# A change to a kernel

A Trainium2 kernel in raw Bass. Each change is traced through the code before it is run; then its result is given, and at the end why.

## The inputs

From the reference program:

~~~python
D_MODEL = 1024
BATCH = 1
SEQ = 1024
DEPTH = 1
DEC_BATCH = 8
DEC_SEQ = 8
PAST_LEN = 8192
PAGE_SIZE = 128
MIX_WIDTH = D_MODEL
WIDTH_A = MIX_WIDTH // 2
WIDTH_B = MIX_WIDTH - WIDTH_A
CHUNK = 128
HEADS_A = 8
HEAD_DIM_A = WIDTH_A // HEADS_A
POOL_WINDOWS = (2, 4, 8, 16)
POOL_GROUPS = len(POOL_WINDOWS)
POOL_GROUP_DIM = WIDTH_B // POOL_GROUPS
POOL_HIST = max(POOL_WINDOWS) - 1
PROJ_WIDTH = 2 * WIDTH_A + WIDTH_B
N_MEM = 256
X_HEADS = 4
X_HEAD_DIM = D_MODEL // X_HEADS
N_EXPERT_GROUPS = 4
EXPERTS_PER_GROUP = 4
N_EXPERTS = N_EXPERT_GROUPS * EXPERTS_PER_GROUP
TOP_K_INNER = 2
D_EXPERT = D_MODEL // 4
EPS = 1e-6
kernel_name = "hymba_gmlp_pool_hmoe_step"
~~~

The reference program's inputs, by name, type and shape:

~~~text
x_prompt: float32 [1, 1024, 1024]
x_sample: float32 [8, 8, 1024]
cache_mem_k: float32 [1, 8, 256, 4, 256]
cache_mem_v: float32 [1, 8, 256, 4, 256]
state_pool: float32 [1, 8, 15, 512]
mem_prompt: float32 [1, 256, 1024]
g_mix: float32 [1, 1024]
w_in: float32 [1, 1024, 1536]
g_v: float32 [1, 512]
w_s: float32 [1, 8, 128, 128]
b_s: float32 [1, 8, 128]
w_pool: float32 [1, 4, 128, 128]
s_pool: float32 [1, 512]
w_out: float32 [1, 1024, 1024]
g_mem: float32 [1024]
g_xattn: float32 [1, 1024]
w_xq: float32 [1, 1024, 1024]
w_xk: float32 [1, 1024, 1024]
w_xv: float32 [1, 1024, 1024]
w_xo: float32 [1, 1024, 1024]
g_ffn: float32 [1, 1024]
w_group: float32 [1, 1024, 4]
b_group: float32 [1, 4]
w_router: float32 [1, 1024, 16]
b_router: float32 [1, 16]
w_gate: float32 [1, 16, 1024, 256]
w_up: float32 [1, 16, 1024, 256]
w_down: float32 [1, 16, 256, 1024]
g_final: float32 [1024]
~~~

## The kernel

This version passes the check below. Parts that the changes do not touch are left out, as marked.

~~~python
from contextlib import ExitStack
import numpy as np
import concourse.bass as bass
from concourse import mybir
F32 = mybir.dt.float32
I32 = mybir.dt.int32
BF16 = mybir.dt.bfloat16
F32R = mybir.dt.float32r
ALU = mybir.AluOpType
ACT = mybir.ActivationFunctionType
AX_X = mybir.AxisListType.X
ds = bass.ds
P = 128
D = 1024
KC = D // P
SEQ = 1024
NB, NL = 8, 8
ROWS_S = NB * NL
NT = SEQ // P + 1
TS = NT - 1
WA = 512
HA, DHA = 8, 64
# ... lines 23 to 26 left out
MC = NM // P
# ... lines 28 to 42 left out
NLP = P // 4
# ... lines 44 to 87 left out
def bcast(ap, n):
    return ap.rearrange("p (a o) -> p a o", o=1).to_broadcast([ap.shape[0], ap.shape[1], n])
def bcast4(ap, n):
    return ap.rearrange("p a (b o) -> p a b o", o=1).to_broadcast([ap.shape[0], ap.shape[1], ap.shape[2], n])
def front_stage(nc, io, keep, base, x1_dram, kt_dram, vt_dram):
    sem = Sems(nc, keep["all"], "f")
    def at(n, s, kb, d=F32):
        return nc.alloc_sbuf_tensor_at("f_" + n, s, d, offset=base + int(kb * KB))
    ps, ident, nhalf, gcol = keep["ps"], keep["ident"], keep["nhalf"], keep["gcol"]
# ... lines 97 to 103 left out
    W = 160
    xin = at("xin", [P, 3, D], W)
    hTh = at("hTh", [P, KC, P], W + 12, F32R)
    xT, hTl = ([at(f"{n}{i}", [P, KC, P], W + (16, 52)[i], d) for i in range(2)] for n, d in (("xT", F32), ("hTl", F32R)))
    cTh, cTl = at("cTh", [P, KC, P], W + 20, F32R), at("cTl", [P, KC, P], W + 24, F32R)
    z = [at(f"z{i}", [P, WA], W + 28 + 2 * i) for i in range(2)]
    u, v = at("u", [P, WA], W + 32), at("v", [P, WA], W + 34)
    poolT = at("poolT", [P, WA], W + 36)
    wsT = at("wsT", [P, HA, P], W + 38)
    wsTs = at("wsTs", [ROWS_S, HA, ROWS_S], W + 42)
    band, bandp = at("band", [P, NG, P], W + 44), at("bandp", [P, NG, P], W + 46)
# ... lines 115 to 121 stand in the diff
    mTh = [cTh, at("mTh", [P, KC, P], W + 38, F32R)]
    mTl = [cTl, at("mTl", [P, KC, P], W + 42, F32R)]
    nat = [[z[0], u], [v, poolT]]
    kT = [at(f"kT{m}", [P, KC, P], W + 4 + 4 * m) for m in range(MC)]
# ... lines 126 to 129 left out
    c_ld, m_ld, wk0_ld, win_ld = sem("c_ld"), sem("m_ld", MC), sem("wk0_ld", 2), sem("win_ld", 3)
    rg_ld, x_ld, mix_ld, band_ld = sem("rg_ld", 2), sem("x_ld", 3), sem("mix_ld"), sem("band_ld")
    rhi_ok, rlo_ok, whi_ok, wlo_ok = (sem(n) for n in ("rhi_ok", "rlo_ok", "whi_ok", "wlo_ok"))
# ... lines 133 to 148 stand in the diff
        def load_x(s):
            sp.dma_start(xin[:, s % 3, :], io["x"][ORD[s] * P:(ORD[s] + 1) * P, :]).then_inc(x_ld[s % 3], 16)
        def load_xT(s):
# ... lines 152 to 163 left out
        sp.dma_start(gcol[:, :], io["gcol"]).then_inc(c_ld, 16)
# ... lines 165 to 173 left out
        load_win(0)
        load_x(0)
        load_win(1)
# ... lines 177 to 183 stand in the diff
        sp.wait_ge(sq_ok, MC)
        load_xT(1)
        sp.wait_ge(kv_ps, 4)
        sp.dma_start(flat(rg_raw[1]), rg_src[4]).then_inc(rg_ld[1], 16)
        store_k(1)
        for m in range(MC):
            sp.wait_ge(kT_ok, m + 1)
            sp.dma_start(kt_dram[:, :, m * P:(m + 1) * P], kT[m][:, :, :]).then_inc(kT_st, 16)
# ... lines 192 to 197 left out
        for m in range(MC):
            sp.wait_ge(vT_ok, m + 1)
            sp.dma_start(vt_dram[:, :, m * P:(m + 1) * P], kT[m][:, :, :]).then_inc(kT_st, 16)
        store_v(1)
        sp.wait_ge(kT_st, 16 * 2 * MC)
# ... lines 203 to 205 left out
        sp.dma_start(io["pool_s"][:, 0:HIST - NL, :], io["state"][:, NL:HIST, :]).then_inc(k_st, 16)
        for s in range(1, NT + 1):
            if s == 1:
# ... lines 209 to 219 stand in the diff
            sp.wait_ge(x1_ok, 2 * s)
            sp.dma_start(x1_dram[ORD[s - 1] * P:(ORD[s - 1] + 1) * P, :], xin[:, (s - 1) % 3, :]).then_inc(
                x1_st[(s - 1) % 3], 16)
            if s + 2 < NT:
                sp.wait_ge(u_ps, s + 1)
                load_xT(s + 2)
                sp.wait_ge(x1_st[(s - 1) % 3], 16 * ((s - 1) // 3 + 1))
                load_x(s + 2)
        for b in range(3):
            sp.wait_ge(x1_st[b], 16 * len(range(b, NT, 3)))
# ... lines 230 to 232 left out
        sp.wait_ge(cv_st, 16 * 2)
        sp.wait_ge(smp_st, 16 * 2)
    def pool_program(pool):
        pool.memset(ident[:, :], 0.0).then_inc(const_ok, 1)
# ... lines 237 to 240 left out
        def rms(c, n, width, ok):
            pool.tensor_scalar(st[:, c + 1:c + 2], st[:, c:c + 1], 1.0 / width, EPS, ALU.mult, ALU.add).then_inc(ok, 1)
# ... lines 243 to 247 left out
        def x_rms(s):
            pool.wait_ge(sq_ok, MC + s + 1)
            if s >= 2:
                pool.wait_ge(vg_ok, s - 1)
                pool.wait_ge(z_ok, s - 1)
                pool.wait_ge(u_ok, s - 1)
# ... lines 254 to 256 left out
        pool.affine_select(out=wsTs[:, :, :], in_=wsTs[:, :, :], compare_op=ALU.is_ge, fill=0.0, base=0,
                           pattern=[[0, HA], [1, ROWS_S]], channel_multiplier=-1).then_inc(const_ok, 1)
        pool.tensor_tensor(w_pool[:, :, :].rearrange("p g n -> p (g n)"), w_pool[:, :, :].rearrange("p g n -> p (g n)"),
                           mixed[:, :], ALU.mult).then_inc(const_ok, 1)
        pool.affine_select(out=wsT[:, :, :], in_=wsT[:, :, :], compare_op=ALU.is_ge, fill=0.0, base=0,
                           pattern=[[0, HA], [1, P]], channel_multiplier=-1).then_inc(const_ok, 1)
        for s in range(NT):
# ... lines 264 to 269 left out
            if s == TS or s == 0:
                pool.wait_ge(v_ok, s + 1)
                dst = io["chunk_v_p"] if s else io["chunk_v_s"]
                pool.dma_start(dst, v[0:P if s else ROWS_S, :]).then_inc(cv_st, 16)
# ... lines 274 to 276 left out
                else:
                    pool.dma_start(io["pool_s"][:, HIST - NL:HIST, :], z[0][0:ROWS_S, :]).then_inc(smp_st, 16)
    def act_program(act, start_attention):
        def hi_slab(n, quarters=range(4)):
            raw, hi, _ = PLACE[n]
            for q in quarters:
# ... lines 283 to 286 left out
                act.copy(hi[:, 2 * q:2 * q + 2, :], raw[:, 2 * q:2 * q + 2, :]).then_inc(rhi_ok, 1)
        def hi_win(i):
            act.wait_ge(c_ld, 16)
# ... lines 290 to 293 left out
        def hi_mem(m, chunks=range(KC)):
            act.wait_ge(c_ld, 16)
# ... lines 296 to 307 left out
        def square(s):
            act.wait_ge(x_ld[s % 3], x_in(s))
            act.wait_ge(sq_ok, MC + s)
            if s == 1:
                act.wait_ge(kT_ok, MC)
            if s >= 2:
                act.wait_ge(r_ok, 2 * (MC + s) - 2)
            act.activation(squares, xin[:, s % 3, :], ACT.Square,
                           accum_out=st[:, 8 + 4 * (s % 2):9 + 4 * (s % 2)]).then_inc(sq_ok, 1)
        def hi_hT(s):
            act.wait_ge(x_ld[s % 3], x_in(s))
            if s:
                act.wait_ge(u_ps, s)
            act.copy(hTh[:, :, :], xT[s % 2][:, :, :]).then_inc(hTh_ok, 1)
# ... lines 322 to 350 left out
        for s in range(NT + 1):
            if s == NT:
                start_attention(act)
            if s >= 1:
                act.wait_ge(pool_ps, s)
                if s == 1:
                    act.wait_ge(v_st[1], 16 * MC)
                else:
                    act.wait_ge(y_ps, s - 1)
                act.copy(poolT[:, :], ps[:, 6, :]).then_inc(poolT_ok, 1)
            if s < NT:
                act.wait_ge(v_ps, s + 1)
# ... lines 363 to 366 left out
                else:
                    act.wait_ge(mix_ps, s)
                if s == 1:
                    act.wait_ge(cv_st, 16)
# ... lines 371 to 376 left out
                if s + 1 < NT:
                    square(s + 1)
            if s >= 1:
                act.wait_ge(y_ps, s)
# ... lines 381 to 388 stand in the diff
                    act.wait_ge(v_st[1], 16 * MC)
                act.activation(u[:, :], ps[:, 2, :], ACT.Gelu_apprx_tanh, scale=xr(s)).then_inc(u_ok, 1)
                if s + 1 < NT:
                    hi_hT(s + 1)
                if s == 0:
                    hi_slab(5)
    def dve_program(dve, start_attention):
# ... lines 396 to 413 left out
        def lo_hT(s):
            dve.wait_ge(hTh_ok, 2 * KC + s + 1)
            dve.tensor_tensor(hTl[s % 2][:, :, :], xT[s % 2][:, :, :], hTh[:, :, :].bitcast(F32),
                              ALU.subtract).then_inc(hT_ok, 1)
        dve.wait_ge(c_ld, 16)
# ... lines 419 to 432 left out
        for m in range(MC):
            dve.wait_ge(vT_ps, m + 1)
            dve.wait_ge(kT_st, 16 * MC)
# ... lines 436 to 439 left out
        for s in range(NT + 1):
            if s == NT:
                start_attention(dve)
            if s >= 1:
# ... lines 444 to 456 stand in the diff
                dve.scalar_tensor_tensor(out=v[:, :], in0=v[:, :], scalar=st[:, 18:19], in1=gv[:, :],
                                         op0=ALU.mult, op1=ALU.mult).then_inc(v_ok, 1)
            if s >= 1:
                dve.wait_ge(yh_ok, s)
# ... lines 461 to 467 stand in the diff
                if s >= 1:
                    dve.wait_ge(pool_ps, s)
                else:
# ... lines 471 to 475 left out
                if s + 1 < NT:
                    lo_hT(s + 1)
                if s == 0:
                    lo_slab(5)
            if s >= 1:
                for h in range(2):
                    dve.wait_ge(out_ps, 2 * (s - 1) + h + 1)
                    half = xin[:, (s - 1) % 3, h * 512:(h + 1) * 512]
                    dve.tensor_tensor(half, half, ps[:, 7 if h == 0 else 5, :], ALU.add).then_inc(x1_ok, 1)
    def pe_program(pe, start_attention):
# ... lines 486 to 500 left out
        def project(s, i, bank, done):
            for c in range(KC):
                if s == 0:
                    pe.wait_ge(wlo_ok, KC * i + c + 1)
                pe.matmul(ps[:, bank, :], hTh[:, c, :], win_h[i][:, c, :], start=(c == 0), stop=False)
# ... lines 506 to 520 stand in the diff
            for g in range(NG):
                cols = slice(g * P, (g + 1) * P)
                last = pe.matmul(ps[:, 6, cols], z[s % 2][:, cols], band[:, g, :], start=True, stop=(s == 1))
                if s != 1:
                    last = pe.matmul(ps[:, 6, cols], z[(s + 1) % 2][:, cols], bandp[:, g, :], start=False, stop=True)
            last.then_inc(pool_ps, 1)
            pe.wait_ge(v_ok, s + 1)
# ... lines 528 to 536 stand in the diff
            if s == 0:
                pe.wait_ge(const_ok, 3 + 2)
            for g in range(NG):
# ... lines 540 to 549 stand in the diff
                if h == 0 and s >= 1:
                    pe.wait_ge(x1_ok, 2 * s - 1)
                if s == 0:
                    pe.wait_ge(rlo_ok, 4 * (5 + h))
                hi, lo = PLACE[4 + h][1:]
                last = split_product(pe, ps[:, 7 if h == 0 else 5, :],
                                     [((cTh[:, c, :], cTl[:, c, :]), (hi[:, c, :], lo[:, c, :])) for c in range(KC)])
                last.then_inc(out_ps, 1)
# ... lines 558 to 563 left out
        for m in range(MC):
            if m:
                pe.wait_ge(kT_ok, m)
            for c in range(KC):
                last = pe.transpose(ps[:, c // 4, c % 4 * P:(c % 4 + 1) * P],
                                    nat[m][c // 4][:, c % 4 * P:(c % 4 + 1) * P], ident[:, :])
            last.then_inc(kT_ps, 1)
        slab(3)
        for m in range(MC):
            pe.wait_ge(nat_ok, 7 + m)
            for c in range(KC):
                last = pe.transpose(ps[:, 6 - 2 * m + c // 4, c % 4 * P:(c % 4 + 1) * P],
                                    nat[m][c // 4][:, c % 4 * P:(c % 4 + 1) * P], ident[:, :])
            last.then_inc(vT_ps, 1)
        for s in range(NT + 1):
# ... lines 579 to 584 stand in the diff
                if s == 0:
                    pe.wait_ge(nat_ok, 8)
                else:
                    pe.wait_ge(vsq_ok, s)
                project(s, 0, 3, v_ps)
# ... lines 590 to 593 left out
            if s < NT:
                if s >= 1:
                    pe.wait_ge(z_ok, s)
                else:
# ... lines 598 to 608 stand in the diff
    SCALE = float(XD) ** -0.5
    F = keep["front"]
    sem = Sems(nc, keep["all"], "t")
    def at(n, s, kb, d=F32):
        return nc.alloc_sbuf_tensor_at("t_" + n, s, d, offset=base + int(kb * KB))
    X, ps, ident, nhalf = (keep[n] for n in ("x", "ps", "ident", "nhalf"))
# ... lines 615 to 646 left out
    NF = 2 * KC
    turned = lambda b: ps[:, b:b + 2, :].rearrange("p b (c t) -> p (b c) t", t=P)
# ... lines 649 to 656 left out
    def sp_early(sp, part):
        if part == 0:
            sp.wait_ge(F["v_ps"], NT)
            for q in range(2):
                sp.dma_start(w_q[:, 4 * q:4 * q + 4, :], io["w_xq"][:, 4 * q:4 * q + 4, :]).then_inc(wq_ld, 16)
            sp.wait_ge(F["u_ps"], NT)
            sp.wait_ge(F["x1_st"][0], 16)
            for g in range(2):
                sp.dma_start(xS[g * ROWS_S:(g + 1) * ROWS_S, :], x1_dram[TS * P:TS * P + ROWS_S, :]).then_inc(xS_ld, 16)
            for q in range(2):
                sp.dma_start(wqT[:, 4 * q:4 * q + 4, :], io["w_xqT"][:, 4 * q:4 * q + 4, :]).then_inc(wqT_ld, 16)
            sp.wait_ge(F["kT_st"], 16 * 2 * MC)
            sp.dma_start(KT[:, :, :], kt_dram).then_inc(kt_ld, 16)
            for i in range(2):
                load_kv(sp, i)
# ... lines 672 to 680 stand in the diff
            for q in range(2):
                sp.dma_start(w_o[:, 4 * q:4 * q + 4, :], io["w_xo"][:, 4 * q:4 * q + 4, :]).then_inc(wo_ld, 16)
    keep["att"] = dict(sc_ps=sc_ps, out_ps=out_ps, tp_ps=tp_ps, x2_ok=x2_ok)
    def sp_program(sp):
# ... lines 685 to 698 left out
        sp.wait_ge(fold_ps, NF)
# ... lines 700 to 702 left out
    def pool_program(pool):
        pool.wait_ge(F["c_ld"], 16)
        pool.tensor_scalar(gxs[:, :], gx, SCALE, None, ALU.mult).then_inc(zero_ok, 1)
        pool.wait_ge(F["u_ps"], NT)
        pool.memset(qT[:, :, :, :], 0.0).then_inc(zero_ok, 1)
        for n in range(NT):
            pool.wait_ge(sq_ok, TH0 + n + 1)
            pool.tensor_scalar(st[:, 4 * n + 1:4 * n + 2], st[:, 4 * n:4 * n + 1], 1.0 / D, EPS, ALU.mult,
                               ALU.add).then_inc(r_ok, 1)
# ... lines 712 to 714 left out
            if n == 0:
                pool.wait_ge(r_ok, 2 * TH0 + 2)
                pool.wait_ge(F["out_ps"], 2 * NT)
                for g in range(2):
                    rows = slice(g * ROWS_S, (g + 1) * ROWS_S)
                    pool.wait_ge(zero_ok, 6 + 2 + g)
                    pool.tensor_copy(xS2[rows, :], xS[rows, g * 512:(g + 1) * 512]).then_inc(zero_ok, 1)
                pool.wait_ge(zero_ok, 6 + 4)
    def act_early(act):
        act.wait_ge(xS_ld, 32)
        act.wait_ge(sq_ok, TH0)
        act.activation(F["junk"][:, :], xS[:, :], ACT.Square, accum_out=st[:, 0:1]).then_inc(sq_ok, 1)
    def act_program(act, start_routing):
        def square(t):
            act.wait_ge(x_ld[0 if t < 3 else 1 if t < 7 else 2], (48, 64, 16)[0 if t < 3 else 1 if t < 7 else 2])
            act.wait_ge(sq_ok, TH0 + t + 1)
            act.activation(junk[t >= 2][:, :], X[:, t, :], ACT.Square, accum_out=st[:, 4 * t + 4:4 * t + 5]).then_inc(sq_ok, 1)
        def fold_hi(k):
            act.wait_ge(fold_ps, k + 1)
            if k < KC:
                if k == 0:
                    act.wait_ge(zero_ok, 6 + 1)
                act.activation(WKh[:, k, :], wide(fold_bank(k)), ACT.Identity, scale=gxs[:, k:k + 1]).then_inc(fh_ok, 1)
            else:
                if k == KC + 4:
                    act.wait_ge(zero_ok, 6 + 4)
                act.copy(VWh[k - KC][:, :], wide(fold_bank(k))).then_inc(fh_ok, 1)
        def exps(k, bank, out, scale):
            act.wait_ge(nb_ok, k + 1)
            c = XH * (k % 3)
            for h in range(XH):
                last = act.activation(out[:, h * NM:(h + 1) * NM], wide(bank)[:, h * NM:(h + 1) * NM], ACT.Exp,
                                      bias=sm[:, 1, c + h:c + h + 1], scale=scale,
                                      accum_out=sm[:, 2, c + h:c + h + 1])
            last.then_inc(exp_ok, 1)
        def sample_out(n):
            act.wait_ge(pv_ps, 2)
            act.copy(oS[:, n, :], wide(2 + 2 * n)).then_inc(oS_ok, 1)
        def hi_hT(t):
            act.wait_ge(th_ps, TR0 + t + 2)
            if t == 0:
                act.wait_ge(tp_ps, 2)
            elif t >= 2:
                act.wait_ge(sc_ps, 2 * (t - 1))
            act.copy(hTh[t % 2][:, :, :], turned(0)).then_inc(hTh_ok, 1)
# ... lines 760 to 762 left out
        for k in range(4):
            fold_hi(k)
        exps(0, 2, ES[:, 0, :], SCALE)
# ... lines 766 to 780 stand in the diff
        act.wait_ge(r_ok, 2 * TH0 + 4)
        exps(2, 2, E, st[:, 6:7])
        hi_hT(1)
        for t in range(TS + 1):
            if t >= 1:
                act.wait_ge(tp_ps, 2 + t)
                if t >= 2:
                    act.wait_ge(out_ps, 2 * (t - 1))
                act.copy(pTh[:, :, :], turned(4)).then_inc(pTh_ok, 1)
# ... lines 790 to 803 left out
    def dve_program(dve, scaled):
        def fold_lo(k):
            dve.wait_ge(fh_ok, k + 1)
            b = fold_bank(k)
            if k < KC:
                dve.scalar_tensor_tensor(out=WKl[:, k, :], in0=wide(b), scalar=gxs[:, k:k + 1],
                                         in1=WKh[:, k, :].bitcast(F32), op0=ALU.mult, op1=ALU.subtract).then_inc(fl_ok, 1)
            else:
                dve.tensor_tensor(VWl[k - KC][:, :], wide(b), VWh[k - KC][:, :].bitcast(F32), ALU.subtract).then_inc(
                    fl_ok, 1)
# ... lines 814 to 825 left out
        def normalise(k, out):
# ... lines 827 to 830 left out
            dve.tensor_tensor(by_head(out), by_head(out), bcast(sm[:, 0, c:c + XH], NM), ALU.mult).then_inc(p_ok, 1)
        def turned_p(n):
# ... lines 833 to 835 left out
            dve.tensor_copy(pS[:, n, :, :], turned(2 + 2 * n)).then_inc(pS_ok, 1)
        def turned_o(n):
            dve.wait_ge(oT_ps, n + 1)
            for b in range(4):
                own = (4 * n + b) * NL
                last = dve.tensor_copy(oT[:, :, own:own + NL], turned(2 + 2 * n)[:, :, b * QC:b * QC + NL])
            last.then_inc(oT_ok, 1)
        def lo_hT(t):
            dve.wait_ge(hTh_ok, HT0 + t + 1)
            dve.tensor_tensor(hTl[t % 2][:, :, :], turned(0), hTh[t % 2][:, :, :].bitcast(F32), ALU.subtract).then_inc(hT_ok, 1)
# ... lines 846 to 852 left out
        for k in range(4):
            fold_lo(k)
        maxima(0, 2, (ks_ps, 1))
        fold_lo(4)
        normalise(0, ES[:, 0, :])
        for k in range(5, 8):
            fold_lo(k)
        maxima(1, 4, (ks_ps, 2))
        fold_lo(8)
# ... lines 862 to 879 stand in the diff
        for g in range(2):
# ... lines 881 to 887 stand in the diff
                dve.tensor_tensor(pTl[:, :, :], turned(4), pTh[:, :, :].bitcast(F32), ALU.subtract).then_inc(pT_ok, 1)
            if 1 <= t < TS:
                maxima(2 + t, 2, (sc_ps, 2 * t + 2))
            if 1 <= t and t + 1 < TS:
                lo_hT(t + 1)
# ... lines 893 to 900 left out
            if t >= 1:
                for h in range(2):
# ... lines 903 to 905 left out
                    dve.wait_ge(out_ps, 2 * (t - 1) + h + 1)
                    x = X[:, t - 1, h * 512:(h + 1) * 512]
                    dve.tensor_tensor(x, x, ps[:, 6 + h, :], ALU.add).then_inc(x2_ok, 1)
# ... lines 909 to 924 left out
    def pe_program(pe, turn_scaled):
        def fold(k):
            b = fold_bank(k)
            if k == 0:
                pe.wait_ge(F["x1_ok"], 2 * NT)
                pe.wait_ge(wqT_ld, 32)
                pe.wait_ge(kt_ld, 16)
            elif k == 1:
                pe.wait_ge(qT_ok, 1)
            elif k == NF - 1:
                pe.wait_ge(hT_ok, HT0 + 1)
            else:
                pe.wait_ge(fl_ok, k - 1)
            if k < KC:
                for h in range(XH):
                    for d in range(DC):
                        last = pe.matmul(ps[:, b + h // 2, h % 2 * NM:(h % 2 + 1) * NM], wqT[:, DC * h + d, k * P:(k + 1) * P],
                                         KT[:, DC * h + d, :], start=(d == 0), stop=(d == DC - 1))
            else:
                j = k - KC
                h, m = j // MC, j % MC
                if j == 0:
                    pe.wait_ge(vt_ld, 16)
                    pe.wait_ge(wo_ld, 32)
                for n in range(2):
                    for d in range(DC):
                        last = pe.matmul(ps[:, b + n, :], VT[:, DC * h + d, m * P:(m + 1) * P],
                                         w_o[:, DC * h + d, n * 512:(n + 1) * 512], start=(d == 0), stop=(d == DC - 1))
            last.then_inc(fold_ps, 1)
# ... lines 954 to 964 left out
        def turn_p(n):
            pe.wait_ge(p_ok, n + 1)
            for j in range(KC):
                last = pe.transpose(ps[:, 2 + 2 * n + j // 4, j % 4 * P:(j % 4 + 1) * P], ES[:, n, j * P:(j + 1) * P],
                                    ident[:, :])
            last.then_inc(tp_ps, 1)
# ... lines 971 to 988 left out
        def turn(t):
            pe.wait_ge(x_ld[0 if t < 3 else 1 if t < 7 else 2], (48, 64, 16)[0 if t < 3 else 1 if t < 7 else 2])
            pe.wait_ge(hT_ok, HT0 + t) if t else pe.wait_ge(fl_ok, 14)
            for c in range(KC):
                last = pe.transpose(ps[:, c // 4, c % 4 * P:(c % 4 + 1) * P], X[:, t, c * P:(c + 1) * P], ident[:, :])
            last.then_inc(th_ps, 1)
# ... lines 995 to 1007 left out
        def out(t, n):
# ... lines 1009 to 1013 left out
            split_product(pe, ps[:, 6 + n, :], [((pTh[:, j, :], pTl[:, j, :]), (VWh[j][:, n * 512:(n + 1) * 512],
                                                                               VWl[j][:, n * 512:(n + 1) * 512]))
                                                for j in range(KC)]).then_inc(out_ps, 1)
        pe.wait_ge(qS_ok, 1)
        for j in range(4):
            last = pe.transpose(ps[:, 0, j * P:(j + 1) * P], qS[:, j * P:(j + 1) * P], ident[:, :])
        last.then_inc(qT_ps, 1)
        for k in range(4):
            fold(k)
        pe.wait_ge(qT_ok, 1)
        sample_scores(0)
        for k in range(4, 8):
            fold(k)
        sample_scores(1)
        fold(8)
# ... lines 1029 to 1056 stand in the diff
            turn_probs(t)
            if t + 1 < TS:
                scores(t + 1, 1)
            if t + 2 < TS:
                turn(t + 2)
# ... lines 1062 to 1070 left out
        keep[name] = nc.alloc_sbuf_tensor_at("r_" + name, shape, F32, offset=top)
# ... lines 1072 to 1074 left out
    sb("stack", [P, NL2])
    sb("before", [P, P])
# ... lines 1077 to 1089 left out
    at = n % RING * FC * D
    sp.dma_start(keep["raw"][p][:, at:at + FC * D], io["w_e"][n * P:(n + 1) * P, p * FC * D:(p + 1) * FC * D]).then_inc(
        keep["w_ld"][p], 16)
def routing_stage(nc, io, keep, base, h_dram, acc_dram):
    sem = Sems(nc, keep["all"], "r")
    X, ps, ident, nhalf, xs = (keep[n] for n in ("x", "ps", "ident", "nhalf", "xs"))
    WT, IDX, TAB, GATE = (keep[n] for n in ("wt", "idx", "tab", "gate"))
# ... lines 1097 to 1100 left out
    IDXR, IDXF = keep["idxr"], keep["idxf"]
    ORD = [TS] + list(range(TS))
    gffn, wr, bcol, stack, before, cst, tok, pad, c_ld = (
        keep[n] for n in ("gffn", "wr", "bcol", "stack", "before", "cst", "tok", "pad", "rc_ld"))
# ... lines 1105 to 1160 left out
    def sp_program(sp):
# ... lines 1162 to 1173 left out
        sp.wait_ge(A_["out_ps"], 2 * TS)
# ... lines 1175 to 1182 left out
        sp.dma_start(X[:, TS - 1, :], io["g_final"].to_broadcast([P, D])).then_inc(keep["front"]["c_ld"], 16)
    def pool_program(pool):
        pool.wait_ge(A_["sc_ps"], 2 * TS)
        pool.memset(ones_b[:, :], 1.0).then_inc(ones_ok, 1)
        for n in range(NT):
            pool.wait_ge(sq_ok, SQ0 + n + 1)
            pool.tensor_scalar(st[:, 4 * n + 1:4 * n + 2], st[:, 4 * n:4 * n + 1], 1.0 / D, EPS, ALU.mult,
                               ALU.add).then_inc(r_ok, 1)
# ... lines 1191 to 1194 left out
    def square(act, n):
        act.wait_ge(sq_ok, SQ0 + n)
        act.wait_ge(A_["x2_ok"], 2 * n + 1)
        act.activation(junk[:, :], X[:, ORD[n], :], ACT.Square, accum_out=st[:, 4 * n:4 * n + 1]).then_inc(sq_ok, 1)
# ... lines 1199 to 1202 left out
    def act_program(act):
        def copy_logits(n):
            act.wait_ge(lg_ps, n + 1)
            act.activation(lgT[:, n, :], logit(n), ACT.Identity, bias=bcol[:, :]).then_inc(lgT_ok, 1)
# ... lines 1207 to 1209 left out
        act.wait_ge(c_ld, 16 * keep["routing_loads"])
# ... lines 1211 to 1213 left out
        for n in range(NT):
# ... lines 1215 to 1217 left out
            act.copy(hT[n % 2][:, :, :], ps[:, BT(n), :].rearrange("p b (c t) -> p (b c) t", t=P)).then_inc(hT_ok, 1)
            if n == 0:
# ... lines 1220 to 1222 left out
                act.copy(before_b[:, :], before[:, :]).then_inc(bf_ok, 1)
                act.copy(irow_b[:, :], irow).then_inc(bf_ok, 1)
# ... lines 1225 to 1237 left out
        act.wait_ge(A_["out_ps"], 2 * TS)
        for q, stored in h_st[XS - 2:]:
            act.wait_ge(q, stored + 16)
        for p in range(2):
            act.wait_ge(keep["w_ld"][p], 16)
            act.copy(keep["Wh"][p][:, 0:FC * D], keep["raw"][p][:, 0:FC * D]).then_inc(keep["hi_ok"][p], 1)
# ... lines 1244 to 1249 left out
        act.copy(keep["Wh"][2][:, 0:FC * D], keep["raw"][2][:, 0:FC * D]).then_inc(keep["hi_ok"][2], 1)
    def turn(pe, n):
        pe.wait_ge(xs_ok, n + 1)
        if n >= 2:
            pe.wait_ge(hT_ok, HT0 + n - 1)
        for c in range(KC):
            last = pe.transpose(ps[:, BT(n).start + c // 4, c % 4 * P:(c % 4 + 1) * P], xs[n % XS][:, c * P:(c + 1) * P],
                                ident[:, :])
        last.then_inc(tr_ps, 1)
    def pe_program(pe):
# ... lines 1260 to 1269 left out
        def turn_logits(n):
            pe.wait_ge(lgT_ok, n + 1)
            pe.matmul(ps[:, 7, n * NL2:(n + 1) * NL2], lgT[:, n, :], stack[:, :], start=True, stop=True).then_inc(lgt_ps, 1)
        pe.wait_ge(c_ld, 16 * keep["routing_loads"])
# ... lines 1274 to 1302 left out
    def scaled(dve, n):
        dve.wait_ge(r_ok, 2 * SQ0 + 2 * n + 2)
        if n == 0:
            dve.wait_ge(c_ld, 16 * keep["routing_loads"])
# ... lines 1307 to 1441 left out
        last = pe.matmul(out, xl, wh, start=False, stop=(n == len(pairs) - 1))
    return last
def experts_stage(nc, io, keep, h_dram, acc_dram):
# ... lines 1445 to 1447 left out
    def at(n, s, kb, d=F32):
        return nc.alloc_sbuf_tensor_at("e_" + n, s, d, offset=keep["base"] + int(kb * KB))
    ps, ident, IDX, IDXR, IDXF, TAB, GATE, X, st = (
        keep[n] for n in ("ps", "ident", "idx", "idxr", "idxf", "tab", "gate", "x", "ast"))
# ... lines 1452 to 1465 left out
    tr_ps, xTh_ok, xT_ok, gu_ps, sg_ok, a_ok, aT_ps, aTh_ok, aT_ok, dn_ps, y_ok = (
        sem(n) for n in ("tr_ps", "xTh_ok", "xT_ok", "gu_ps", "sg_ok", "a_ok", "aT_ps", "aTh_ok", "aT_ok", "dn_ps",
                         "y_ok"))
    turned = ps[:, 0:2, :].rearrange("p b (c t) -> p (b c) t", t=P)
# ... lines 1470 to 1561 left out
    def act_program(act):
# ... lines 1563 to 1571 left out
        def round_xT(j, like):
# ... lines 1573 to 1575 left out
            act.copy(xTh[like % 2][:, :, :], turned).then_inc(xTh_ok, 1)
# ... lines 1577 to 1579 left out
        def square(j):
            act.wait_ge(y_ok, 2 * j + 2)
            act.wait_ge(sq_ok, SQ0 + j)
            if j >= EARLY + 2:
                act.wait_ge(f_ok, j - EARLY - 1)
            c = 3 * (j % 2)
            act.activation(junk[:, :], ring[:, j % 4, :], ACT.Square, accum_out=st[:, c:c + 1]).then_inc(sq_ok, 1)
        def step(s, like):
# ... lines 1588 to 1592 left out
            if like >= 1:
                act.wait_ge(aT_ps, s)
            act.activation(sg[:, :], ps[:, 2 + like % 2, 0:FE], ACT.Silu).then_inc(sg_ok, 1)
            round_piece(s + 2, (0,))
            act.wait_ge(aT_ps, s + 1)
            if like >= 1:
                act.wait_ge(dn_ps, 2 * s)
            act.copy(aTh[:, :, :], ps[:, 6, 0:FC * P].rearrange("p (c t) -> p c t", t=P)).then_inc(aTh_ok, 1)
# ... lines 1601 to 1606 left out
    def dve_program(dve, tables):
# ... lines 1608 to 1631 left out
        def add_rows(j):
            dve.wait_ge(a_ld, 16 * (j + 1))
            for h in range(2):
                v, half = j % 4, slice(h * 512, (h + 1) * 512)
                dve.wait_ge(dn_ps, 2 * j + 1 + h)
                dve.tensor_tensor(ring[:, v, half], ps[:, 4 + h, :], ring[:, v, half], ALU.add).then_inc(y_ok, 1)
# ... lines 1638 to 1646 left out
        def step(s, like):
# ... lines 1648 to 1652 left out
            dve.scalar_tensor_tensor(out=sg[:, :], in0=sg[:, :], scalar=GATE[:, ds(s, 1)],
                                     in1=ps[:, 2 + like % 2, FE:2 * FE], op0=ALU.mult, op1=ALU.mult).then_inc(a_ok, 1)
# ... lines 1655 to 1658 left out
            dve.tensor_tensor(aTl[:, :, :], ps[:, 6, 0:FC * P].rearrange("p (c t) -> p c t", t=P),
                              aTh[:, :, :].bitcast(F32), ALU.subtract).then_inc(aT_ok, 1)
# ... lines 1661 to 1668 left out
    def pe_program(pe, gates):
        def turn(j, like):
            pe.wait_ge(x_ld[j % XG], 16 * (j // XG) + 16)
            if like >= 1:
                pe.wait_ge(xT_ok, j)
            for c in range(KC):
                last = pe.transpose(ps[:, c // 4, c % 4 * P:(c % 4 + 1) * P], xg[:, j % XG, c * P:(c + 1) * P],
                                    ident[:, :])
            last.then_inc(tr_ps, 1)
        def weights(q, off, at):
            return Wh[q][:, ds(off + at, 512)], Wl[q][:, ds(off + at, 512)]
        def gate_up(j, like, n, off):
            pe.wait_ge(xT_ok, j + 1)
            if like >= 2:
                pe.wait_ge(a_ok, j - 1)
# ... lines 1684 to 1688 left out
        def turn_a(j, like):
            pe.wait_ge(a_ok, j + 1)
            if like >= 1:
                pe.wait_ge(aT_ok, j)
            for c in range(FC):
                last = pe.transpose(ps[:, 6, c * P:(c + 1) * P], sg[:, c * P:(c + 1) * P], ident[:, :])
            last.then_inc(aT_ps, 1)
        def down(like, n, off, ready, free):
            pe.wait_ge(aT_ok, ready)
            pe.wait_ge(lo_ok[2], n)
            for h in range(2):
                if like >= 1:
                    pe.wait_ge(y_ok, free[h])
# ... lines 1702 to 1726 left out
def build(nc, io):
    x1_dram = nc.dram_tensor("x1_rows", [NT * P, D], F32, kind="Internal").ap()
    kt_dram = nc.dram_tensor("kt_cols", [P, KC, NM], F32, kind="Internal").ap()
    vt_dram = nc.dram_tensor("vt_cols", [P, KC, NM], F32, kind="Internal").ap()
    h_dram = nc.dram_tensor("h_rows", [NT * P, D], F32, kind="Internal").ap()
    acc_dram = nc.dram_tensor("acc_rows", [NT * P, D], F32, kind="Internal").ap()
    with ExitStack() as ctx:
        sb = lambda c, n, s, d=F32: c.enter_context(nc.sbuf_tensor(n, s, d))
        keep = {"all": ctx}
        keep["ps"] = ctx.enter_context(nc.psum_tensor("ps", [P, 8, 512], F32))
        keep["ident"] = sb(ctx, "ident", [P, P])
# ... lines 1738 to 1748 left out
        keep["wt"] = nc.alloc_sbuf_tensor_at("wt", [P, 2, NT], F32, offset=x_at - 256)
# ... lines 1750 to 1761 left out
        front = front_stage(nc, io, keep, base, x1_dram, kt_dram, vt_dram)
# ... lines 1763 to 1797 left out
def kernel(**inputs):
# ... lines 1799 to 1802 left out
    arrays, io = {}, {}
    def give(name, a):
        a = np.ascontiguousarray(a)
        arrays["in_" + name] = a
        io[name] = nc.dram_tensor("in_" + name, a.shape, mybir.dt.from_np(a.dtype), kind="ExternalInput").ap()
# ... lines 1808 to 1815 left out
    turned = lambda rows: rows.reshape(-1, P, KC, P).transpose(0, 3, 2, 1).reshape(-1, P, D)
# ... lines 1817 to 1829 left out
    give("s_pool", np_in["s_pool"].reshape(1, WA))
    w_s = np_in["w_s"][0]
    give("wsT", w_s.transpose(2, 0, 1))
    wsTs = np.zeros((ROWS_S, HA, ROWS_S), f)
    for b in range(NB):
        wsTs[b * NL:(b + 1) * NL, :, b * NL:(b + 1) * NL] = w_s[:, 0:NL, 0:NL].transpose(2, 0, 1)
    give("wsTs", wsTs)
    band, bandp = banded()
    give("band", band.transpose(1, 0, 2, 3))
    give("bandp", bandp.transpose(1, 0, 2, 3))
# ... lines 1840 to 1848 stand in the diff
    give("state", np_in["state_pool"][0])
    kc = np_in["cache_mem_k"][0].reshape(NB, NM, XH, DC, P).transpose(0, 4, 2, 3, 1)
    give("kc", kc.reshape(NB, P, 2 * D))
    vc = np_in["cache_mem_v"][0].reshape(NB, MC, P, D).transpose(0, 2, 1, 3)
    give("vc", vc.reshape(NB, P, 2 * D))
    give("g_ffn", np_in["g_ffn"])
    give("g_final", np_in["g_final"].reshape(1, D))
    w_r = np.zeros((D, NLP), f)
    w_r[:, 0:NL2] = np.concatenate([np_in["w_group"][0], np_in["w_router"][0]], axis=1)
# ... lines 1858 to 1861 left out
    give("stack", np.tile(np.eye(NLP, dtype=f)[:, 0:NL2], (P // NLP, 1)))
    give("before", np.triu(np.ones((P, P), f), 1))
    at = np.arange(NE) % RING * FC * D
    order = np.r_[TS, np.arange(TS)]
    give("cst", np.concatenate([np.arange(4, 0, -1), [-1], P * np.arange(1, NT), np.arange(NTAB),
                                np.diff(at, prepend=0), np.arange(P), np.tile(order, 2)]).astype(f)[None])
# ... lines 1868 to 1880 left out
    for n, s in outs:
        io[n] = nc.dram_tensor("out_" + n, s, F32, kind="ExternalOutput").ap().rearrange(views[n])
# ... lines 1883 to 1886 left out
~~~

## The check

Each version is built for the chip and then run in the instruction-level simulator with its race detector on. The run must end, and the outputs must be finite and agree with the reference within bounds. A version can fail by a data race, a semaphore race, a deadlock, NaN or inf, wrong values, a read of memory that it has not written, or a refusal by the build. The simulator fills memory that was never written with NaN and refuses most reads of bytes that still belong to an earlier tile.

## Change 1, to the kernel above

~~~diff
--- before.py
+++ after.py
@@ -115,7 +115,7 @@
     w_pool, gv = at("w_pool", [P, NG, P], W + 48), at("gv", [P, WA], W + 50)
     junk = at("junk", [P, D], W + 52, BF16)
     mixed = at("mixed", [P, WA], W + 56)
-    bias = at("bias", [P, 2, HA], W + 58)
+    bias_s, biasT = at("bias_s", [HA, ROWS_S], W + 58), at("biasT", [P, HA // 2, P], W + 42)
     st = at("st", [P, 24], W + 58.25)
     squares, squares_v = ps[:, 0:2, :].rearrange("p b n -> p (b n)"), ps[:, 3, :]
     memT = [at(f"memT{m}", [P, KC, P], W + (24, 42)[m]) for m in range(MC)]
@@ -133,16 +133,17 @@
     const_ok, kv_ps, nat_ok, kT_ps, kT_ok = (sem(n) for n in ("const_ok", "kv_ps", "nat_ok", "kT_ps", "kT_ok"))
     k_st, v_st, kT_st, vT_ps, vT_ok = sem("k_st"), sem("v_st", 2), sem("kT_st"), sem("vT_ps"), sem("vT_ok")
     (sq_ok, r_ok, tr_ps, hTh_ok, hT_ok, v_ps, z_ps, u_ps, vg_ok, vsq_ok, vr_ok, v_ok, z_ok,
-     u_ok, pool_ps, mix_ps, mixed_ok, poolT_ok, a_ok, y_ps, aT_ps, yh_ok, ah_ok, y_ok, aT_ok, out_ps, x1_ok) = (
+     u_ok, pool_ps, mix_ps, mixed_ok, poolT_ok, a_ok, y_ps, uT_ps, yh_ok, ah_ok, y_ok, aT_ok, out_ps, x1_ok) = (
         sem(n) for n in ("sq_ok", "r_ok", "tr_ps", "hTh_ok", "hT_ok", "v_ps", "z_ps",
                          "u_ps", "vg_ok", "vsq_ok", "vr_ok", "v_ok", "z_ok", "u_ok", "pool_ps", "mix_ps", "mixed_ok",
-                         "poolT_ok", "a_ok", "y_ps", "aT_ps", "yh_ok", "ah_ok", "y_ok", "aT_ok", "out_ps", "x1_ok"))
+                         "poolT_ok", "a_ok", "y_ps", "uT_ps", "yh_ok", "ah_ok", "y_ok", "aT_ok", "out_ps", "x1_ok"))
     x1_st, cv_st, smp_st = sem("x1_st", 3), sem("cv_st"), sem("smp_st")
     WIN = (1, 2, 0)
     ORD = [TS] + list(range(TS))
     flat = lambda t: t[:, :, :].rearrange("p c n -> p (c n)")
     turned = lambda b: ps[:, b, :].rearrange("p (c t) -> p c t", t=P)
     turned2 = ps[:, 0:2, :].rearrange("p b (c t) -> p (b c) t", t=P)
+    gated = mixed[:, :].rearrange("p (c t) -> p c t", t=P)
     x_in = lambda s: 32 * (s // 3 + 1) + (16 if s % 3 else 0)
     xr = lambda s: st[:, 10 + 4 * (s % 2):11 + 4 * (s % 2)]
     def sp_program(sp, start_attention):
@@ -177,7 +178,7 @@
         sp.wait_ge(kv_ps, 2)
         sp.dma_start(flat(rg_raw[0]), rg_src[3]).then_inc(rg_ld[0], 16)
         for dst, src in ((bandp[:, :, :], io["bandp"][:, 1]), (w_pool[:, :, :], io["w_pool"]),
-                         (gv[:, :], io["g_v"].to_broadcast([P, WA])), (bias[:, :, :], io["bias"]),
+                         (gv[:, :], io["g_v"].to_broadcast([P, WA])), (bias_s[:, :], io["bias_s"]),
                          (mixed[:, :], io["s_pool"].to_broadcast([P, WA])), (z[1][:, :], io["hist"])):
             sp.dma_start(dst, src).then_inc(mix_ld, 16)
         store_k(0)
@@ -209,11 +210,13 @@
                 sp.wait_ge(pool_ps, 1)
                 sp.dma_start(band[:, :, :], io["band"][:, 0]).then_inc(band_ld, 16)
                 sp.dma_start(bandp[:, :, :], io["bandp"][:, 0]).then_inc(band_ld, 16)
+                sp.wait_ge(mix_ps, 1)
+                sp.dma_start(biasT[:, :, :], io["biasT"]).then_inc(band_ld, 16)
                 sp.wait_ge(u_ps, 1)
                 load_xT(2)
             if s == 2:
                 sp.wait_ge(pool_ps, 2)
-                sp.wait_ge(band_ld, 32)
+                sp.wait_ge(band_ld, 48)
                 sp.dma_start(band[:, :, :], io["band"][:, 1]).then_inc(band_ld, 16)
             if s >= TS:
                 start_attention(sp, s - TS)
@@ -381,8 +384,8 @@
                 if s >= 2:
                     act.wait_ge(out_ps, 2 * (s - 1))
                 act.copy(cTh[:, KC // 2:KC, :], turned(6)).then_inc(yh_ok, 1)
-                act.wait_ge(aT_ps, s)
-                act.copy(cTh[:, 0:KC // 2, :], turned(5)).then_inc(ah_ok, 1)
+                act.wait_ge(a_ok, s)
+                act.copy(cTh[:, 0:KC // 2, :], gated).then_inc(ah_ok, 1)
             if s < NT:
                 act.wait_ge(u_ps, s + 1)
                 if s == 0:
@@ -444,13 +447,14 @@
                 if s == 1:
                     dve.wait_ge(const_ok, 3 + 2)
                 dve.wait_ge(mix_ps, s)
-                at = 0 if s == 1 else 1
-                dve.tensor_tensor(mixed[:, :].rearrange("p (h d) -> p h d", d=DHA),
-                                  ps[:, 5, :].rearrange("p (h d) -> p h d", d=DHA), bcast(bias[:, at, :], DHA),
-                                  ALU.add).then_inc(mixed_ok, 1)
+                if s == 1:
+                    dve.tensor_copy(gated, turned(5)).then_inc(mixed_ok, 1)
+                else:
+                    dve.wait_ge(band_ld, 48)
+                    dve.tensor_tensor(gated, turned(5), biasT[:, :, :], ALU.add).then_inc(mixed_ok, 1)
                 dve.wait_ge(mixed_ok, s)
-                dve.wait_ge(u_ok, s)
-                dve.tensor_tensor(u[:, :], u[:, :], mixed[:, :], ALU.mult).then_inc(a_ok, 1)
+                dve.wait_ge(uT_ps, s)
+                dve.tensor_tensor(gated, gated, turned(2), ALU.mult).then_inc(a_ok, 1)
             if s < NT:
                 dve.wait_ge(vr_ok, 2 * s + 2)
                 dve.wait_ge(mix_ld, 16 * 9)
@@ -461,7 +465,7 @@
                 dve.tensor_tensor(cTl[:, KC // 2:KC, :], turned(6), cTh[:, KC // 2:KC, :].bitcast(F32),
                                   ALU.subtract).then_inc(y_ok, 1)
                 dve.wait_ge(ah_ok, s)
-                dve.tensor_tensor(cTl[:, 0:KC // 2, :], turned(5), cTh[:, 0:KC // 2, :].bitcast(F32),
+                dve.tensor_tensor(cTl[:, 0:KC // 2, :], gated, cTh[:, 0:KC // 2, :].bitcast(F32),
                                   ALU.subtract).then_inc(aT_ok, 1)
             if s < NT:
                 dve.wait_ge(z_ps, s + 1)
@@ -506,15 +510,20 @@
                 pe.matmul(ps[:, bank, :], hTl[s % 2][:, c, :], win_h[i][:, c, :], start=False, stop=False)
                 last = pe.matmul(ps[:, bank, :], hTh[:, c, :], win_l[i][:, c, :], start=False, stop=(c == KC - 1))
             last.then_inc(done, 1)
+        def turn_u(s):
+            pe.wait_ge(u_ok, s + 1)
+            for c in range(WA // P):
+                last = pe.transpose(ps[:, 2, c * P:(c + 1) * P], u[:, c * P:(c + 1) * P], ident[:, :])
+            last.then_inc(uT_ps, 1)
         def mix(s):
             if s == 0:
                 pe.wait_ge(mix_ld, 16 * 9)
                 pe.wait_ge(const_ok, 3 + 1)
             if s == 1:
-                pe.wait_ge(band_ld, 32)
+                pe.wait_ge(band_ld, 48)
                 pe.wait_ge(const_ok, 3 + 3)
             if s == 2:
-                pe.wait_ge(band_ld, 48)
+                pe.wait_ge(band_ld, 64)
             pe.wait_ge(z_ok, s + 1)
             if s >= 1:
                 pe.wait_ge(y_ok, s)
@@ -528,9 +537,13 @@
             if s >= 1:
                 pe.wait_ge(x1_ok, 2 * s)
             rows, wt = (P, wsT) if s else (ROWS_S, wsTs)
-            for h in range(HA):
-                last = pe.matmul(ps[0:rows, 5, h * DHA:(h + 1) * DHA], wt[0:rows, h, 0:rows],
-                                 v[0:rows, h * DHA:(h + 1) * DHA], start=True, stop=True)
+            for q in range(HA // 2):
+                for h in (2 * q, 2 * q + 1):
+                    lane = ps[h % 2 * DHA:(h % 2 + 1) * DHA, 5, q * P:q * P + rows]
+                    last = pe.matmul(lane, v[0:rows, h * DHA:(h + 1) * DHA], wt[0:rows, h, 0:rows], start=True, stop=s > 0)
+                    if s == 0:
+                        last = pe.matmul(lane, ident[0:HA, h:h + 1].to_broadcast([HA, DHA]), bias_s[:, :], start=False,
+                                         stop=True)
             last.then_inc(mix_ps, 1)
         def turn_mixed(s):
             pe.wait_ge(poolT_ok, s + 1)
@@ -540,10 +553,6 @@
                 last = pe.matmul(ps[:, 6, g * P:(g + 1) * P], w_pool[:, g, :], poolT[:, g * P:(g + 1) * P],
                                  start=True, stop=True)
             last.then_inc(y_ps, 1)
-            pe.wait_ge(a_ok, s + 1)
-            for c in range(WA // P):
-                last = pe.transpose(ps[:, 5, c * P:(c + 1) * P], u[:, c * P:(c + 1) * P], ident[:, :])
-            last.then_inc(aT_ps, 1)
         def out(s):
             pe.wait_ge(aT_ok, s + 1)
             for h in range(2):
@@ -579,6 +588,7 @@
             if s == NT:
                 start_attention(pe, 0)
             if s >= 1:
+                turn_u(s - 1)
                 mix(s - 1)
             if s < NT:
                 pe.wait_ge(hT_ok, 2 * KC + s + 1)
@@ -598,11 +608,11 @@
                     pe.wait_ge(vT_ok, MC)
                 project(s, 1, 4, z_ps)
                 if s >= 1:
-                    pe.wait_ge(u_ok, s)
+                    pe.wait_ge(a_ok, s)
                 project(s, 2, 2, u_ps)
             if s >= 1:
                 out(s - 1)
-    keep["front"] = dict(c_ld=c_ld, v_ps=v_ps, z_ps=z_ps, u_ps=u_ps, y_ps=y_ps, aT_ps=aT_ps, out_ps=out_ps, x1_ok=x1_ok, x1_st=x1_st, kT_st=kT_st, cv_st=cv_st,
+    keep["front"] = dict(c_ld=c_ld, v_ps=v_ps, z_ps=z_ps, u_ps=u_ps, y_ps=y_ps, aT_ok=aT_ok, mixed_ok=mixed_ok, out_ps=out_ps, x1_ok=x1_ok, x1_st=x1_st, kT_st=kT_st, cv_st=cv_st,
                          smp_st=smp_st, tr_ps=tr_ps, hTh_ok=hTh_ok, hT_ok=hT_ok, sq_ok=sq_ok, r_ok=r_ok, const_ok=const_ok, u_ok=u_ok, yh_ok=yh_ok, junk=junk)
     return sp_program, pool_program, act_program, dve_program, pe_program
 def attention_stage(nc, io, keep, base, x1_dram, kt_dram, vt_dram):
@@ -672,9 +682,10 @@
         else:
             sp.wait_ge(F["y_ps"], NT)
             sp.wait_ge(F["cv_st"], 16 * 2)
+            sp.wait_ge(F["mixed_ok"], NT)
             for i in range(2, 4):
                 load_kv(sp, i)
-            sp.wait_ge(F["aT_ps"], NT)
+            sp.wait_ge(F["aT_ok"], NT)
             sp.wait_ge(sq_ok, TH0 + 1)
             sp.dma_start(VT[:, :, :], vt_dram).then_inc(vt_ld, 16)
             sp.wait_ge(qS_ps, 1)
@@ -766,15 +777,12 @@
         for k in range(4, 8):
             fold_hi(k)
         exps(1, 4, ES[:, 1, :], SCALE)
-        fold_hi(8)
-        fold_hi(9)
-        fold_hi(10)
-        for k in range(11, 14):
+        for k in range(8, 14):
             fold_hi(k)
+        hi_hT(0)
+        square(0)
         sample_out(0)
         sample_out(1)
-        hi_hT(0)
-        square(0)
         fold_hi(14)
         square(1)
         fold_hi(15)
@@ -862,18 +870,17 @@
         normalise(1, ES[:, 1, :])
         fold_lo(9)
         turned_p(0)
-        fold_lo(10)
-        fold_lo(11)
         turned_p(1)
-        fold_lo(12)
-        fold_lo(13)
+        for k in range(10, 14):
+            fold_lo(k)
         lo_hT(0)
         turned_o(0)
+        turned_o(1)
         fold_lo(14)
-        turned_o(1)
         fold_lo(15)
         maxima(2, 2, (sc_ps, 2))
         normalise(2, E[:, :])
+        lo_hT(1)
         dve.memset(X[ROWS_S:P, TS, :], 0.0)
         dve.wait_ge(outS_ps, 1)
         dve.wait_ge(zero_ok, 6 + 4)
@@ -881,7 +888,6 @@
             rows, cols = slice(g * ROWS_S, (g + 1) * ROWS_S), slice(g * 512, (g + 1) * 512)
             last = dve.tensor_tensor(X[0:ROWS_S, TS, cols], xS2[rows, :], ps[rows, 6, :], ALU.add)
         last.then_inc(x2_ok, 1)
-        lo_hT(1)
         for t in range(TS + 1):
             if t >= 1:
                 dve.wait_ge(pTh_ok, t)
@@ -1029,28 +1035,26 @@
         fold(9)
         turn_p(0)
         fold(10)
+        turn_p(1)
         sample_values(0)
-        fold(11)
-        turn_p(1)
-        fold(12)
-        fold(13)
+        for k in range(11, 15):
+            fold(k)
+        turn(0)
         sample_values(1)
-        turn(0)
-        fold(14)
+        fold(15)
         turn_o(0)
         turn_o(1)
         scores(0, 0)
         scores(0, 1)
-        fold(15)
         pe.wait_ge(oT_ok, 2)
-        pe.wait_ge(fl_ok, 15)
+        pe.wait_ge(fl_ok, NF)
         for c in range(KC):
+            if c == 5:
+                turn(1)
             for g in range(2):
                 last = pe.matmul(ps[g * ROWS_S:(g + 1) * ROWS_S, 6, :], oT[:, c, :], w_o[:, c, g * 512:(g + 1) * 512],
                                  start=(c == 0), stop=(c == KC - 1))
         last.then_inc(outS_ps, 1)
-        pe.wait_ge(fl_ok, NF)
-        turn(1)
         for t in range(TS):
             if t + 1 < TS:
                 scores(t + 1, 0)
@@ -1840,9 +1844,8 @@
     give("w_pool", np_in["w_pool"][0].transpose(1, 0, 2))
     give("g_v", np_in["g_v"])
     b_s = np_in["b_s"][0]
-    rows_b = np.zeros((P, HA), f)
-    rows_b[0:ROWS_S] = np.concatenate([b_s[:, 0:NL].T] * NB)
-    give("bias", np.stack([rows_b, b_s.T], axis=1))
+    give("bias_s", np.tile(b_s[:, 0:NL], (1, NB)))
+    give("biasT", np.repeat(b_s.reshape(HA // 2, 2, P).transpose(1, 0, 2), DHA, axis=0))
     hist = np.zeros((P, WA), f)
     hist[0:NB * HIST] = np_in["state_pool"][0].reshape(NB * HIST, WA)
     give("hist", hist)
~~~

### Trace

1. The diff in order.
 - `bias` [P,2,HA] becomes `bias_s` [8,64] at W+58 and `biasT` [P,4,128] at W+42.
 - `aT_ps` becomes `uT_ps`; `gated` is a channel-major view of `mixed`.
 - SP loads `bias_s` on `mix_ld`, and `biasT` as a third `band_ld` load after `mix_ps` 1; band waits rise by 16.
 - ACT fills `cTh[:, 0:4]` from `gated` after `a_ok`.
 - DVE adds the bias and multiplies by `turned(2)` into `gated`; `cTl` also reads `gated`.
 - PE gains `turn_u` (bank 2), `mix` writes bank 5 channel-major, and the old transposes of `u` go; `project(s, 2, 2)` waits on `a_ok`.
 - `keep["front"]` and the attention loads use `mixed_ok` and `aT_ok`.
 - Attention: folds, turns and sample steps are reordered on ACT, DVE and PE.
 - Host: `bias_s` and `biasT` arrays.

2. Space. `biasT` is 4·128·4 = 2048 bytes, W+42 to W+44, exactly `wsTs` (8·64·4 = 2048). `wsT` ends at W+42 and `band` starts at W+44. `bias_s` is 64·4 = 256 bytes, W+58 to W+58.25, where `st` begins. Does the `biasT` load overwrite a live `wsTs`? Only `mix(0)` reads `wsTs` on PE, and SP waits `mix_ps` 1 first. Closed.

3. Counts of `band_ld`. At s = 1 SP issues band, bandp and biasT: 48. At s = 2 it waits 48 and then issues band: 64. PE `mix(1)` waits 48 and `mix(2)` waits 64; DVE waits 48 from its s = 2 on. The fourth load cannot fill the 48, since SP waits for 48 before issuing it. `mix_ld` keeps nine loads, and `mix(0)` waits 16*9, so `bias_s` is present.

4. Does SP's new wait on `mix_ps` 1 close a cycle? `mix(0)` runs at PE's s = 1, before `project(1, …)`, and needs `u_ok` 1, `z_ok` 1, `v_ok` 1 and constants, all from step 0. The delayed `load_xT(2)` serves step 2. No cycle.

5. Mix arithmetic. For h = 2q + r the output is `ps[64r:64r+64, 5, 128q:128q+rows]`, lhsT `v[0:rows, 64h:64h+64]`, rhs `wt[0:rows, h, 0:rows]`: row d, column t gets the sum over source rows of v·wsT, the transpose of the old product. Channel 128q+64r+d lies on partition 64r+d of block q, which is `turned(2)`'s layout, since `turn_u` puts u[t, 128c+p] at [p, c, t]. `biasT` is `b_s.reshape(4,2,P)` transposed to [2,4,P] and repeated 64 times, so partition p, block q holds head 2q + p//64. In the sample case lhsT is column h of `ident[0:8]` broadcast to 64 columns, so each output row adds `bias_s[h, :]`, tiled b·8+l like the rows. Values agree.

6. PSUM flags. At s = 0 the first matmul of a lane has start and the bias matmul follows at once without it, so the bits just set make it add. The PSUM page of the Trainium skill says a start clears the bits, not the data, of the bank over the written quadrants. Even h touches quadrants 0–1 and odd h 2–3; a later q clears bits of a finished group only. Data stands.

7. At s = 1 DVE copies all of `turned(5)`, but sample mix writes only columns 128q to 128q+63. Is the rest unwritten? The vT transposes wrote `ps[:, 6 - 2*m + c // 4, …]`, for m = 1 banks 4 and 5 over all 128 partitions and 512 columns. Those columns hold finite old data and belong to token rows 64–127 alone, padding of the sample tile. Matmul columns keep tokens apart in `out`, so they do not mix.

8. Bank 2. `turn_u(s)` waits `u_ok` s+1, after ACT's Gelu read bank 2. DVE reads it after `uT_ps`. `project(s, 2, 2)` waits `a_ok` s, incremented by the instruction that reads bank 2. At s = 1 that is `a_ok` 1, from mix(0). For s = 8 it is `a_ok` 8. The `u` rewrite on ACT follows `u_ps` s+1, and PE matmuls complete in program order, so the transposes are over.

9. Bank 5. DVE reads before `a_ok`, then `aT_ok`; `out(s)` waits `aT_ok` s+1 before writing bank 5; the next `mix` waits `x1_ok` 2s. Each DVE instruction has one PSUM input.

10. `gated`. The write, `mixed_ok` s, the wait and the multiply are ordered; ACT waits `a_ok`, DVE waits `ah_ok` before reading for `cTl`. The next rewrite follows on DVE after that `ah_ok`. First use waits `const_ok` 3+2, the pool product that read `mixed` as s_pool. For `cTh`, the removed `aT_ps` wait loses nothing: ACT passes `out_ps` 2(s−1) just above.

11. Cycle at PE's new `a_ok` wait? DVE's step s needs `mix_ps` s and `uT_ps` s, both issued earlier by PE, and, from its previous trip, `out_ps` of step s−2, also earlier. Closed.

12. Attention loads. `load_kv` 2–3 waits `mixed_ok` NT, after `biasT` and `mix` reads; VT waits `aT_ok` NT, after the last `gated` read. At s = NT `start_attention(pe, 0)` precedes `turn_u(8)`; its body is left out, so whether it touches bank 2 cannot be tested here.

13. Folds. `fold(1)` waits `qT_ok`, which fits odd folds on banks 0–1, even on 6–7. `fold(14)` waits `fl_ok` 13; `turn(0)` waits `fl_ok` 14, so banks 0–1 are read. `fold(15)` waits `hT_ok` HT0+1, after `lo_hT(0)`. `turn(1)` follows the wait on `fl_ok` NF and uses banks 0–1, apart from the bank 6 accumulation it splits.

14. Order across queues. ACT: folds to 13, `hi_hT(0)`, `square(0)`, sample_outs, fold 14. PE: folds to 14, `turn(0)`, `sample_values(1)`, `fold(15)`, `turn_o`. DVE: folds to 13, `lo_hT(0)`, both `turned_o`, folds 14–15. `sample_out` needs `pv_ps` 2, reached after `turn(0)`, which needs only `fl_ok` 14, `x_ld` and its hT position. `fold(15)` needs `lo_hT(0)`, which precedes `turned_o`. DVE's `lo_hT(1)` needs `hi_hT(1)` on ACT, after `exps(2, …)`, and `turn(1)`, none waiting on later DVE work. No cycle in the printed lines. `hi_hT(0)` keeps its own `tp_ps` 2 wait, now met by earlier `turn_p(1)`; whether `junk[0]` shares bytes with sample buffers lies in left-out lines.

15. Weighing. No printed line gives a failure. The riskiest new access is DVE's read of bank 2 against the next u projection, closed by `pe.wait_ge(a_ok, s)`. Residual risk: hidden aliases or early attention use of bank 2, which would show as a race. The forecast is a pass.

Verdict before the run: it passes the check (chance of passing: 70 in 100).

### Result

The version passed the check.

## Why change 1 passed

A near version failed with a data race:

~~~text
RaceCondition: Single-core race (core 0)
WRITE(t_ring2_133) without proper synchronization with prior op READ(f_biasT_114) which is DVE instruction #145, but this WRITE is only synchronized with DVE instructions through #143. The current op is SDMA packets on HWDGE queue of SP (qSPDynamicHW) engines 0,1,2,3,4,5,6,7,8,9,10,11,12,13,14,15 (#77 on engine 0).
Prior Instruction I-6308 : DVE TensorTensor wait:S[f_band_ld]>=48 out=[dt.float32@f_mixed_112_set:[[512, 128], [1, 512]]] in=[dt.float32@ps_set+2560:[[4096, 128], [1, 512]], dt.float32@f_biasT_114_set:[[512, 128], [1, 512]]] op=AluOpType.add  update:S[f_mixed_ok]++1
[cut]
~~~

From that version to this one:

~~~diff
--- before.py
+++ after.py
@@ -613,5 +613,5 @@
             if s >= 1:
                 out(s - 1)
-    keep["front"] = dict(c_ld=c_ld, v_ps=v_ps, z_ps=z_ps, u_ps=u_ps, y_ps=y_ps, aT_ok=aT_ok, out_ps=out_ps, x1_ok=x1_ok, x1_st=x1_st, kT_st=kT_st, cv_st=cv_st,
+    keep["front"] = dict(c_ld=c_ld, v_ps=v_ps, z_ps=z_ps, u_ps=u_ps, y_ps=y_ps, aT_ok=aT_ok, mixed_ok=mixed_ok, out_ps=out_ps, x1_ok=x1_ok, x1_st=x1_st, kT_st=kT_st, cv_st=cv_st,
                          smp_st=smp_st, tr_ps=tr_ps, hTh_ok=hTh_ok, hT_ok=hT_ok, sq_ok=sq_ok, r_ok=r_ok, const_ok=const_ok, u_ok=u_ok, yh_ok=yh_ok, junk=junk)
     return sp_program, pool_program, act_program, dve_program, pe_program
@@ -683,4 +683,5 @@
             sp.wait_ge(F["y_ps"], NT)
             sp.wait_ge(F["cv_st"], 16 * 2)
+            sp.wait_ge(F["mixed_ok"], NT)
             for i in range(2, 4):
                 load_kv(sp, i)
~~~

The easiest place to break was the tail of `biasT`'s life. The change moves the bias into a 2 KiB buffer at W + 42. DVE reads it in every mix from its s = 2, the last time at s = NT, where the add increments `mixed_ok` to NT. The attention stage then loads its ring over that space from SP.

The older waits there do not cover this read. `F["y_ps"]` at NT is raised by PE's `turn_mixed(8)`, which waits on `poolT_ok`. PE does not wait for that trip's `a_ok` from DVE before that increment (the removed wait on `a_ok` stood after it), and `cv_st` counts other stores.

The near version lacks only the `mixed_ok` entry in `keep["front"]` and `sp.wait_ge(F["mixed_ok"], NT)`. Its message names the pair: the SP load into `t_ring2` against the DVE `TensorTensor` (#145) that reads `f_biasT` and carries `f_mixed_ok++1`. The load was ordered only through DVE #143. Which trip #145 is in is not printed; likely the last.

The new wait needs that very increment, so the read is complete before `load_kv(sp, 2)`. The rule, from the message, is that a DMA write must be ordered after the last engine read of the bytes. Behaviour on a chip: not run.

The trace in hindsight. The forecast was right. Step 12 decided it: it quotes the `mixed_ok` wait and says it follows the `biasT` reads. It did not ask why `y_ps` and `cv_st` fall short, nor that the ring shares these bytes, and step 15 ranked bank 2 as the riskiest access instead.

One step is false. Step 14 says `turn(0)` "needs only `fl_ok` 14, `x_ld` and its hT position"; the code takes the `hT_ok` wait only `if t`, so for t = 0 the waits are `x_ld[0]` at 48 and `fl_ok` at 14.

Step 13's fold banks rest on the left-out `fold_bank`. The pass settles, for the simulator, the doubts over `start_attention(pe, 0)` and bank 2 in step 12 and over `junk[0]` in step 14.

To carry over. When a constant is moved into a buffer whose bytes a later stage loads over, check that the later load is ordered after the constant's last reader; a semaphore of another engine covers it only if that engine's waits before that increment, direct or through other engines, cover the reader.
